# A change to a kernel

A Trainium2 kernel in raw Bass. Each change is traced through the code before it is run; then its result is given, and at the end why.

## The inputs

From the reference program:

~~~python
D_MODEL = 1024
BATCH = 1
SEQ = 512
DEPTH = 2
GRID_W = 64
CTX_LEN = 256
HEAD_DIM = 64
ATTN_HEADS = 8
KV_HEADS = 2
Q_PER_KV = ATTN_HEADS // KV_HEADS
ATTN_WIDTH = ATTN_HEADS * HEAD_DIM
KV_WIDTH = KV_HEADS * HEAD_DIM
WINDOW = 128
BLOCK = 128
FOURIER_GROUPS = 4
FOURIER_GROUP_DIM = 64
FOURIER_WIDTH = FOURIER_GROUPS * FOURIER_GROUP_DIM
CONV_GROUPS = 4
CONV_WIDTH = 256
CONV_TAPS = 3
MIX_WIDTH = ATTN_WIDTH + FOURIER_WIDTH + CONV_WIDTH
PROJ_SIZES = (ATTN_WIDTH, KV_WIDTH, KV_WIDTH, ATTN_WIDTH,
              FOURIER_WIDTH, FOURIER_WIDTH,
              CONV_WIDTH, CONV_WIDTH, CONV_WIDTH, CONV_WIDTH)
PROJ_WIDTH = 2 * ATTN_WIDTH + 2 * KV_WIDTH + 2 * FOURIER_WIDTH + 4 * CONV_WIDTH
ROPE_FREQS = HEAD_DIM // 4
ROPE_BASE = 10000.0
NORM_EPS = 1e-6
A_HEADS = 6
A_PAIRS = ((128, 1), (512, 4), (2048, 16))
B_HEADS = 4
B_QK_DIM = 32
B_V_DIM = 2 * B_QK_DIM
C_HEADS = 6
C_Q_LORA = 256
C_KV_LORA = 128
C_NOPE = 64
C_ROPE = 32
C_V = 64
ROPE_THETA = 10000.0
def setup_inputs(seed=0):
    out = dict(first_inputs(seed))
    for name, value in second_inputs(seed + 1).items():
        if name != "x":
            out[name + "_2"] = value
    return out
def setup_inputs(seed=0):
    import zlib
    import numpy as np
    out = dict(_drawn_inputs(seed))
    spreads = {}
    factors = {'b_mod': 2.918,
     'sink': 8.0,
     'conv_b': 8.0,
     'q_norm_g_2': 8.0,
     'kv_norm_g_2': 8.0,
     'diff_lambda_2': 7.142,
     'subln_g_2': 6.466}
    for name, (base, spread) in spreads.items():
        noise = np.random.default_rng([zlib.crc32(name.encode()), seed]).standard_normal(out[name].shape)
        drawn = base * np.exp(spread * noise) if base else spread * noise
        out[name] = __import__('jax').numpy.asarray(drawn.astype(out[name].dtype))
    for name, factor in factors.items():
        out[name] = (out[name] * factor).astype(out[name].dtype)
    return out
~~~

## The kernel

This version passes the check below. Parts that the changes do not touch are left out, as marked.

~~~python
from contextlib import ExitStack
import numpy as np
import concourse.bass as bass
from concourse import mybir
F32 = mybir.dt.float32
F32R = mybir.dt.float32r
ALU = mybir.AluOpType
ACT = mybir.ActivationFunctionType
AX_X = mybir.AxisListType.X
P = 128
D = 1024
KD = D // P
# ... lines 13 to 21 left out
A_HEADS, B_HEADS, C_HEADS = 6, 4, 6
# ... lines 23 to 60 left out
    for what, a in (("kv", 512), ("uf", 1280), ("gf", 1536), ("zc", 1792), ("bc", 2048), ("cc", 2304), ("gc", 2560)):
# ... lines 62 to 120 left out
class Signal:
    def __init__(self, nc, ctx, seen, name):
        self.sem = ctx.enter_context(nc.semaphore(name))
        self.seen = seen.setdefault(name, {})
        self.count = 0
    def nth(self, key, by=1):
        self.count += by
        self.seen[key] = self.count
        return by
    def name_latest(self, key):
        self.seen[key] = self.count
    def at(self, key):
        return self.seen.get(key, 1)
    def after(self, key):
        return self.sem, self.at(key)
# ... lines 136 to 146 left out
def _constants():
# ... lines 148 to 190 left out
    pick = np.zeros((2, A_HEADS + B_HEADS), f)
    pick[0, :A_HEADS] = 1.0
    pick[1, A_HEADS:] = 1.0
# ... lines 194 to 206 left out
def _program(nc, I, out, seen):
    ctx = ExitStack()
    with ctx:
        base = -(-nc.sbuf_base // 64) * 64
        names = {}
        def at(name, shape, off, dt=F32):
            n = 4 * int(np.prod(shape[1:]))
            assert base + off + n <= nc.sbuf_usable_end, (name, off, n)
            names[name] = (off, n)
            return nc.alloc_sbuf_tensor_at(name, shape, dt, offset=base + off)
# ... lines 217 to 237 left out
        small = put("small", [P, 3, 8])
        sinks = put("sinks", [P, DEPTH * HEADS])
        lam_c = put("lam_c", [P, 2])
        lam = put("lam", [P, 8])
        table = put("table", [BUCKETS + 2, A_HEADS + B_HEADS])
# ... lines 243 to 314 left out
        qa = put("qa", [P, A_HEADS, SEQ], F32R)
        ka = put("ka", [P, 3, SEQ])
        va_at = off
        va = put("va", [P, XT, A_HEADS * VW])
# ... lines 319 to 322 left out
        strips = put("strips", [P, B_HEADS + A_HEADS - 1, SEQ])
# ... lines 324 to 328 left out
        sums = put("sums", [P, 64])
# ... lines 330 to 338 left out
        K_TWICE = [free_rows["hi", 3 + h % 3] for h in range(A_HEADS)]
        K_LOW = [free_rows["lo", 3 + h % 3] for h in range(A_HEADS)]
# ... lines 341 to 371 left out
        rr = at("rr", [A_HEADS + B_HEADS, SEQ + P], uf_at)
# ... lines 373 to 377 left out
        ps = ctx.enter_context(nc.psum_tensor("ps", [P, 8, 512], F32))
        ps_flat = ps[:].rearrange("p b n -> p (b n)")
        row = nc.dram_tensor("bias_row", [A_HEADS + B_HEADS, SEQ + P], F32).ap()
        gate_row = nc.dram_tensor("gate_row", [DEPTH, 2, D], F32).ap()
        scratch = nc.dram_tensor("bias_rows", [A_HEADS + B_HEADS, P * (SEQ + P)], F32).ap()
        s_aot = Signal(nc, ctx, seen, "aot")
        s_b_hi = Signal(nc, ctx, seen, "b_hi")
        s_b_lo = Signal(nc, ctx, seen, "b_lo")
        s_bias_row = Signal(nc, ctx, seen, "bias_row")
        s_bias_rows = Signal(nc, ctx, seen, "bias_rows")
        s_cond = Signal(nc, ctx, seen, "cond")
        s_cond_w = Signal(nc, ctx, seen, "cond_w")
        s_cond_zero = Signal(nc, ctx, seen, "cond_zero")
        s_consts = Signal(nc, ctx, seen, "consts")
        s_conv_gate = Signal(nc, ctx, seen, "conv_gate")
        s_conv_t = Signal(nc, ctx, seen, "conv_t")
        s_cos_again = Signal(nc, ctx, seen, "cos_again")
        s_dve_step = Signal(nc, ctx, seen, "dve_step")
        s_fmix = Signal(nc, ctx, seen, "fmix")
        s_four_out = Signal(nc, ctx, seen, "four_out")
        s_block_f = Signal(nc, ctx, seen, "block_f")
        s_block_hi = Signal(nc, ctx, seen, "block_hi")
        s_block_lo = Signal(nc, ctx, seen, "block_lo")
        s_sum = Signal(nc, ctx, seen, "sum")
        s_piece_hi = Signal(nc, ctx, seen, "piece_hi")
# ... lines 403 to 408 stand in the diff
        s_first_f = Signal(nc, ctx, seen, "first_f")
        s_joined = Signal(nc, ctx, seen, "joined")
        s_fold_in = Signal(nc, ctx, seen, "fold_in")
        s_folded = Signal(nc, ctx, seen, "folded")
        s_wf_neg = Signal(nc, ctx, seen, "wf_neg")
        s_gate_b = Signal(nc, ctx, seen, "gate_b")
        s_gate_row = Signal(nc, ctx, seen, "gate_row")
        s_mod_g = Signal(nc, ctx, seen, "mod_g")
        s_gated = Signal(nc, ctx, seen, "gated")
        s_glu = Signal(nc, ctx, seen, "glu")
        s_hi = Signal(nc, ctx, seen, "hi")
        s_hi_c = Signal(nc, ctx, seen, "hi_c")
        s_ht = Signal(nc, ctx, seen, "ht")
        s_k_hi = Signal(nc, ctx, seen, "k_hi")
        s_k_lo = Signal(nc, ctx, seen, "k_lo")
        s_kr_all = Signal(nc, ctx, seen, "kr_all")
        s_kr_parts = Signal(nc, ctx, seen, "kr_parts")
        s_lam_exp = Signal(nc, ctx, seen, "lam_exp")
        s_lam_sums = Signal(nc, ctx, seen, "lam_sums")
        s_lat = Signal(nc, ctx, seen, "lat")
        s_lat_t = Signal(nc, ctx, seen, "lat_t")
        s_latn = Signal(nc, ctx, seen, "latn")
        s_layer_consts = Signal(nc, ctx, seen, "layer_consts")
        s_ln = Signal(nc, ctx, seen, "ln")
        s_lo = Signal(nc, ctx, seen, "lo")
# ... lines 434 to 444 left out
        s_paired = Signal(nc, ctx, seen, "paired")
# ... lines 446 to 472 left out
        s_scored = Signal(nc, ctx, seen, "scored")
# ... lines 474 to 567 left out
        def strip(head):
            if head < A_HEADS - 1:
                return strips[:, B_HEADS + head, :]
            if head == A_HEADS - 1:
                return strips_g[:, 1, :]
            return strips[:, head - A_HEADS, :]
        SLOT_ORDER = (3, 0, 2, 1)
        EARLY = 8
        EARLY_AT = (0, 1, 2, 3, 4, 0, 2, 4)
        EARLY_AMONG = ((0, 1), (2,), (3,), (4,), (5,), (6,), (7,), ())
        assert len(EARLY_AT) == EARLY
        def units2():
            def unit(kind, h, i, q, k, v, mask, at_col):
                n, w = P * (i + 1), HD if kind == "b" else VW
                return dict(kind=kind, head=h, i=i, n=n, q=q[:, P * i:P * i + P], k=k[:, 0:n], vs=[v[:, j, w * h:w * h + w] for j in range(i + 1)],
                            mask=mask[:, 384 - P * i:SEQ], col=at_col + HD * h, second=False, first=False)
            pairs, others = [], []
            for h in range(B_HEADS):
                for i in SLOT_ORDER:
                    two = [unit("b", h, i, bq[:, 2 * h + m, :], bk[:, 2 * h + m, :], vb, strip(A_HEADS + h), 384) for m in range(2)]
                    two[0]["first"], two[1]["second"] = True, True
# ... lines 589 to 591 left out
            for h in range(A_HEADS):
                others += [unit("a", h, i, qa[:, h, :], K_TWICE[h], va, strip(h), 0) for i in (SLOT_ORDER if h < A_HEADS - 1 else (3, 2, 1, 0))]
            u = [x for two in pairs[:EARLY // 2] for x in two]
            done = 0
            for n, two in enumerate(pairs[EARLY // 2:]):
                upto = (n + 1) * 34 // len(pairs[EARLY // 2:])
# ... lines 598 to 601 left out
            for i, x in enumerate(u):
# ... lines 603 to 606 left out
                x["sum"] = 4 * (dict(a=0, b=A_HEADS, c=A_HEADS + B_HEADS)[x["kind"]] + x["head"]) + x["i"]
            return u, ranks
        N_S, N_T, N_B = 3, 3, 5
        S_BANKS, T_BANKS, OUT_BANKS = (4, 6, 0), (2, 1, 3), (7, 5)
        UNITS, RANKS = units2()
        STEPS = len(UNITS) + N_B - 1
        FROM = N_B
        LOADS_FROM = EARLY + N_B + 1
        def probs_of(i):
            return strips[:, B_HEADS + EARLY_AT[i], :] if i < EARLY else sc2[(i - EARLY) % N_B]
        LAST = len(RANKS) - 1
        SCORED_LAST = {(u["kind"], u["head"]): i for i, u in enumerate(UNITS)}
        def turns(step):
            i = step - (N_B - 1)
            return UNITS[i]["rank"] if 0 <= i < len(UNITS) else None
        turn_step = {turns(step): step for step in range(STEPS)}
        last_of = {}
        for r, i in enumerate(RANKS):
            last_of[UNITS[i]["kind"], UNITS[i]["head"]] = r
        GROUPS, MIXED, group_of = [[]], {}, {}
        for r, i in enumerate(RANKS):
            if len(GROUPS) == 1 and len(GROUPS[0]) == XT or len([q for q in GROUPS[-1] if UNITS[RANKS[q]]["kind"] != "b"]) == XT:
# ... lines 629 to 631 left out
        for g, ranks in enumerate(GROUPS):
            singles = 0
            for r in ranks:
                u = UNITS[RANKS[r]]
# ... lines 636 to 643 left out
            heads = {(UNITS[RANKS[r]]["kind"], UNITS[RANKS[r]]["head"]) for r in ranks if g == 0 or UNITS[RANKS[r]]["kind"] != "b"}
            assert len(heads) == 1
        assert all(len(group) >= XT for group in GROUPS) and len(GROUPS) % 2 == 1 and GROUPS[-1][-1] == LAST
        def pt_place(y, r):
            u, landing = UNITS[RANKS[r]], raw_of((y, "up"))
# ... lines 649 to 655 left out
        def pt_free(r):
            u = UNITS[RANKS[r]]
            if u["kind"] == "b":
                before = [group_of[q] for q in range(r) if UNITS[RANKS[q]]["kind"] == "b" and UNITS[RANKS[q]]["i"] == u["i"]]
# ... lines 660 to 681 left out
        for step in range(STEPS):
# ... lines 683 to 724 left out
        def _(sp):
# ... lines 726 to 728 left out
            for n, (what, _) in enumerate(stream):
# ... lines 730 to 755 left out
                if what == (0, "out", 1, 0):
                    sp.wait_ge(s_bias_row.sem, 16)
                    for h in range(A_HEADS + B_HEADS):
# ... lines 759 to 773 left out
                sp.dma_start(raw_of(what)[:, 0:width(what)], I["tiles"][n, :, 0:width(what)]).then_inc(landed_sems[place[what] % RAW], 16)
                if what == FIRST[3]:
                    sp.dma_start(res_c[:], I["ctx"][0].rearrange("(t p) d -> p t d", p=P)).then_inc(s_x_landed[2].sem, 16)
            for t in range(XT - 1):
                sp.wait_ge(s_x_final.sem, s_x_final.at((2 * DEPTH - 1, t)))
                sp.dma_start(out[0, P * t:P * t + P, :], res[:, t, :]).then_inc(s_stored.sem, 16)
            for half in range(2):
                a = 512 * half
                sp.wait_ge(s_x_final.sem, s_x_final.at((2 * DEPTH - 1, XT - 1, half)))
                sp.dma_start(out[0, P * (XT - 1):P * XT, a:a + 512], res[:, XT - 1, a:a + 512]).then_inc(s_stored.sem, 16)
            sp.wait_ge(s_stored.sem, 16 * (XT + 1))
        @block.gpsimd
        def _(pool):
            pool.memset(ones[:], 1.0).then_inc(s_ones.sem, s_ones.nth(0))
            pool.memset(cond_w[:], 0.0).then_inc(s_cond_zero.sem, s_cond_zero.nth(0))
            pool.memset(wf[:], 0.0).then_inc(s_wf_zero.sem, s_wf_zero.nth(0))
            def tile_lo_part(i, p):
                what, a = splits[i], PIECE * p
                e = min(width(what), a + PIECE)
                if a % HALF == 0:
                    pool.wait_ge(s_tile_hi.sem, s_tile_hi.at((what, a // HALF)))
                pool.tensor_tensor(w_lo[:, i % SPLIT, a:e], raw_of(what)[:, a:e], w_hi[:, i % SPLIT, a:e].bitcast(F32),
                                   ALU.subtract).then_inc(s_tile_lo.sem, s_tile_lo.nth((what, p)))
                s_tile_lo.name_latest(what)
            def ctx_lo(l, k):
# ... lines 799 to 804 stand in the diff
                    pool.wait_ge(s_proj.sem, s_proj.at((y, "a", 5)))
                pool.wait_ge(s_scores.sem, s_scores.at((y, SCORED_LAST["c", 3 + h] if h < 3 else SCORED_LAST["a", h - 3])))
                for half in range(2):
                    pool.tensor_copy(K_TWICE[h][HD * half:HD * half + HD, :], ka[own, c, :]).then_inc(s_k_twice.sem, s_k_twice.nth((y, h)))
                    pool.wait_ge(s_k_twice.sem, s_k_twice.at((y, h)))
                for half in range(2):
                    pool.tensor_tensor(K_LOW[h][HD * half:HD * half + HD, :], ka[own, c, :], K_TWICE[h][own, :].bitcast(F32),
                                       ALU.subtract).then_inc(s_k_low.sem, s_k_low.nth((y, h)))
                    pool.wait_ge(s_k_low.sem, s_k_low.at((y, h)))
            def second_keys(l):
                pool.wait_ge(s_rows_read.sem, s_rows_read.at(l))
                pool.wait_ge(s_roped.sem, s_roped.at((l, 4)))
                pool.wait_ge(s_proj.sem, s_proj.at((l, ("kv",), 0, 1)))
                pool.wait_ge(s_k_lo.sem, s_k_lo.at((l, 0)))
                for half in range(2):
                    pool.tensor_copy(k_twice[HD * half:HD * half + HD, 1, :], k1[HD:P, :]).then_inc(s_pool_k_hi.sem, s_pool_k_hi.nth(l))
                    pool.wait_ge(s_pool_k_hi.sem, s_pool_k_hi.at(l))
                for half in range(2):
                    pool.tensor_tensor(k_lo[1][HD * half:HD * half + HD, :], k1[HD:P, :], k_twice[HD:P, 1, :].bitcast(F32),
                                       ALU.subtract).then_inc(s_pool_k_lo.sem, s_pool_k_lo.nth(l))
                    pool.wait_ge(s_pool_k_lo.sem, s_pool_k_lo.at(l))
            def head_parts(l, h):
                b, n = HD * (h // 4), TOK if l < DEPTH - 1 else SEQ
                pool.wait_ge(s_scores.sem, s_scores.at((l, len(units1(l)) // HEADS * (h - 1) - 1)))
                pool.tensor_copy(q_parts[b:b + HD, h % 2, 0:n], q1[b:b + HD, h % 4, 0:n]).then_inc(s_pool_q_hi.sem, s_pool_q_hi.nth((l, h)))
# ... lines 830 to 847 left out
            for i, what in enumerate(splits):
# ... lines 849 to 851 left out
                    for k in range(KD):
                        ctx_lo(1, k)
                if what[1:] in (("out", 0, 1), ("out", 0, 0), ("out", 1, 0)):
                    pool.wait_ge(s_tile_lo.sem, s_tile_lo.at(splits[i - 1]))
                if what[1:] == ("out", 0, 1):
                    second_keys(what[0])
                    for n, c in enumerate(SIDES):
                        head_parts(what[0], 2 + n)
                        side_parts(what[0], c)
                    if what[0] > 0:
                        head_parts(what[0], 6)
                        head_parts(what[0], 7)
                if what == (0, "out", 0, 0):
                    head_parts(0, 6)
                if what == (0, "out", 1, 0):
                    head_parts(0, 7)
                if what[1:] == ("o", 0, 0):
                    R = slice(HD, QC)
                    pool.wait_ge(s_kr_parts.sem, s_kr_parts.at(what[0]))
                    pool.wait_ge(s_tile_lo.sem, s_tile_lo.at(splits[i - 1]))
                    pool.tensor_tensor(kc[R, 0, :], qr[R, 1, :], tmp_c[R, 1, :], ALU.add).then_inc(s_kr_all.sem, s_kr_all.nth((what[0], 0)))
                    pool.wait_ge(s_kr_all.sem, s_kr_all.at((what[0], 0)))
                    for h in range(1, C_HEADS):
                        pool.tensor_copy(kc[R, h, :], kc[R, 0, :]).then_inc(s_kr_all.sem, s_kr_all.nth((what[0], h)))
# ... lines 876 to 885 stand in the diff
                    for j in range(PLAIN, FC):
                        for name in ("A11", "A12", "A22"):
                            hi, lo = piece_of(what[0], j, name)
                            pool.wait_ge(s_piece_hi.sem, s_piece_hi.at(((what[0], "ff", j), name)))
                            pool.tensor_tensor(lo, quad_of(what[0], j, name), hi.bitcast(F32),
                                               ALU.subtract).then_inc(s_pool_piece.sem, s_pool_piece.nth(((what[0], "ff", j), name)))
            pool.memset(eps_c[:], LN_EPS).then_inc(s_eps.sem, s_eps.nth(0))
        @block.scalar
        def _(act):
            todo = list(splits)
            def split_next(halves=(0, 1)):
                if not todo:
                    return
                what = todo[0]
                i = split_at[what]
                for n in halves:
                    if n == 0:
                        if what[1] == "down" and what[2] < PLAIN:
                            act.wait_ge(s_product.sem, s_product.at((what[0], FC - PLAIN + what[2], "P2")))
                        elif i >= SPLIT:
                            act.wait_ge(s_mm.sem, s_mm.at(("tile", splits[i - SPLIT])))
                        wait_landed(act, what)
                    a, b = HALF * n, min(HALF * n + HALF, width(what))
                    if a < b:
# ... lines 910 to 993 left out
            def exp1(y, units, i):
                u, buf = units[i], slots(y)[0][:, i % EARLY1, 0:P * len(units[i]["vs"]) + 1]
                act.wait_ge(s_scored.sem, s_scored.at((y, i)))
                act.activation(buf, buf, ACT.Exp, bias=small[:, 0, i % 8:i % 8 + 1], scale=-1.0,
                               accum_out=small[:, 1, i % 8:i % 8 + 1]).then_inc(s_probs.sem, s_probs.nth((y, i)))
# ... lines 999 to 1081 left out
            for l in range(DEPTH):
# ... lines 1083 to 1162 left out
                for j in range(2):
                    if j == 1:
                        act.wait_ge(s_mod.sem, s_mod.at(("sum", 5 + 2 * l)))
# ... lines 1166 to 1192 left out
                                   ACT.Copy).then_inc(s_four_out.sem, s_four_out.nth((l, c, "ctx")))
# ... lines 1194 to 1278 left out
            for l in range(DEPTH):
# ... lines 1280 to 1315 left out
                act.wait_ge(s_bias_rows.sem, 16 * (A_HEADS + B_HEADS))
# ... lines 1317 to 1319 left out
                for h in range(B_HEADS):
                    load_strip(A_HEADS + h, s_strips_b)
# ... lines 1322 to 1337 left out
                def exp2(i):
                    u = UNITS[i]
                    p_ = probs_of(i)[:, 0:u["n"]]
                    act.wait_ge(s_scored.sem, s_scored.at((y, i)))
                    if u["kind"] == "b":
                        total = small[:, 1, i % 8:i % 8 + 1] if u["second"] else sums[:, u["sum"]:u["sum"] + 1]
                        act.activation(p_, p_, ACT.Exp, bias=small[:, 0, i % 8:i % 8 + 1], scale=-1.0,
                                       accum_out=total).then_inc(s_probs.sem, s_probs.nth((y, i)))
                    else:
                        act.activation(p_, p_, ACT.Exp, bias=small[:, 0, i % 8:i % 8 + 1], scale=-1.0).then_inc(s_probs.sem, s_probs.nth((y, i)))
                act.wait_ge(s_lam_sums.sem, s_lam_sums.at(y))
                act.activation(lam[:, 2:4], lam[:, 0:2], ACT.Exp).then_inc(s_lam_exp.sem, s_lam_exp.nth(y))
                for i in range(EARLY - 4):
                    exp2(i)
                split_next()
                for t in range(XT):
                    exp2(EARLY - 4 + t)
# ... lines 1355 to 1371 left out
                exp2(EARLY)
                for step in range(FROM, STEPS):
                    r = turns(step)
                    if r is not None:
                        if not copied_by_vector(r):
# ... lines 1377 to 1379 left out
                            act.activation(pt_place(y, r), ps[:, TURNED["unit", r], 0:UNITS[RANKS[r]]["n"]], ACT.Copy).then_inc(s_pt.sem, s_pt.nth((y, r)))
                    if step == FROM:
                        exp2(EARLY + 1)
                    if EARLY + 2 <= step < len(UNITS):
                        exp2(step)
                    if LOADS_FROM <= step < LOADS_FROM + A_HEADS:
# ... lines 1386 to 1469 left out
        def _(pe):
# ... lines 1471 to 1504 left out
            def add_up(n, b):
# ... lines 1506 to 1508 left out
                m.then_inc(s_mod.sem, s_mod.nth(("sum", n)))
                emptied[b] = s_mod_in.after(("sum", n))
# ... lines 1511 to 1684 left out
            for l in range(DEPTH):
# ... lines 1686 to 1691 left out
                def rows_ready(k, part):
                    if (k, part) in lo_seen:
                        return
                    lo_seen.add((k, part))
# ... lines 1696 to 1731 left out
                if l == 0:
# ... lines 1733 to 1736 left out
                    pe.matmul(ps[0:A_HEADS + B_HEADS, 6, :], table[:], hot[:, 0:SEQ], start=True, stop=True)
                    pe.matmul(ps[0:A_HEADS + B_HEADS, 7, 0:P], table[:], hot[:, SEQ:SEQ + P], start=True, stop=True).then_inc(s_rr_mm.sem, s_rr_mm.nth(0))
# ... lines 1739 to 1815 left out
                    pe.wait_ge(s_four_out.sem, s_four_out.at((l, 1, c) if part == 0 else (l, c, "ctx")))
# ... lines 1817 to 1880 left out
            for l in range(DEPTH):
# ... lines 1882 to 1943 left out
                def score(i):
                    u, b = UNITS[i], S_BANKS[i % N_S]
# ... lines 1946 to 2006 left out
                for i in range(EARLY, EARLY + 2):
# ... lines 2008 to 2026 left out
                def mix(g):
                    kinds = {UNITS[RANKS[r]]["kind"] for r in GROUPS[g]}
                    pe.wait_ge(*emptied[OUT_BANKS[g % 2]])
                    emptied[OUT_BANKS[g % 2]] = s_o_out.after((y, g))
                    if "c" in kinds:
                        pe.wait_ge(s_proj.sem, s_proj.at((y, "vc", XT - 1)))
                        pe.wait_ge(s_vc_ones.sem, s_vc_ones.at(y))
                    if "a" in kinds:
                        pe.wait_ge(s_va_ones.sem, s_va_ones.at(y))
                    for r in GROUPS[g]:
                        u, (b, a), turned = UNITS[RANKS[r]], MIXED[r], pt_place(y, r)
                        if copied_by_vector(r):
                            pe.wait_ge(s_pt_b.sem, s_pt_b.at((y, r)))
                        else:
                            pe.wait_ge(s_pt.sem, s_pt.at((y, r)))
                        for j, v in enumerate(u["vs"]):
                            for half in (0, HD):
                                m = pe.matmul(ps[half:half + HD, b, a:a + v.shape[1]], turned[:, P * j + half:P * j + half + HD], v,
                                              start=j == 0, stop=j == len(u["vs"]) - 1)
                    m.then_inc(s_mixed.sem, s_mixed.nth((y, g)))
                for i in range(EARLY + 2, EARLY + N_S):
                    score(i)
                for step in range(FROM, STEPS):
                    if EARLY + N_S <= step < len(UNITS):
                        score(step)
                    r = turns(step)
                    if r is not None:
                        if r - 2 in (group[-1] for group in GROUPS):
# ... lines 2055 to 2061 stand in the diff
                        emptied[b] = s_pt_b.after((y, r)) if copied_by_vector(r) else s_pt.after((y, r))
                        for j in range(len(UNITS[i]["vs"])):
                            m = pe.transpose(ps[:, b, P * j:P * j + P], probs_of(i)[:, P * j:P * j + P], ident[:])
                        m.then_inc(s_turned.sem, s_turned.nth((y, r)))
                    if step in turn_at:
                        turn_chunk(turn_at[step], TURNED["chunk", turn_at[step]])
                for kh in (0, 1):
                    w = both_parts(begin((y, "o", 0, kh)), lambda r: r.rearrange("p (k c) -> p k c", k=4))
                    for t in range(XT):
                        if kh == 0:
                            pe.wait_ge(*emptied[4 + t])
                            emptied[4 + t] = s_resid.after((y, 1, 0, t))
                        for k in range(4):
                            need((y, "o", 0, kh), 512 * (k + 1))
                            if t == 0:
                                pe.wait_ge(s_lo.sem, s_lo.at((y, "m", CHUNKS[4 * kh + k])))
                            m = mm3(ps[:, 4 + t, :], both_parts(G, lambda r: r[:, 4 * kh + k, P * t:P * t + P]),
                                    both_parts(w, lambda r: r[:, k, :]), kh == 0 and k == 0, kh == 1 and k == 3)
                            if kh == 0 and t == 0 and k == 0:
                                mix(len(GROUPS) - 1)
                        m.then_inc(s_mm.sem, s_mm.nth((y, "o", 0, t) if kh else (y, "o part", 0, t)))
                        if kh == 0 and t > 0:
                            turn_chunk(REST[t - 1], t - 1)
                    left((y, "o", 0, kh))
                ws = []
# ... lines 2087 to 2198 left out
        def _(dve):
            V = nc.vector
            def step(ins):
                ins.then_inc(s_dve_step.sem, s_dve_step.nth("latest"))
                dve.wait_ge(s_dve_step.sem, s_dve_step.count)
# ... lines 2204 to 2209 left out
            def attend(y, units, first):
                s_, t_, width, (n_s, n_t, n_o, n_b) = slots(y)
                def scored(i):
# ... lines 2213 to 2216 left out
                    V.tensor_tensor_reduce(s_[:, i % n_b, 0:n], ps_flat[:, o0 + CTX:o0 + CTX + n], u["mask"], 1.0,
                                           u["sink"], ALU.add, ALU.min,
                                           small[:, 0, i % 8:i % 8 + 1]).then_inc(s_scored.sem, s_scored.nth((y, i)))
                def divide(i):
                    dve.wait_ge(s_probs.sem, s_probs.at((y, i)))
                    V.reciprocal(small[:, 2, i % 8:i % 8 + 1], small[:, 1, i % 8:i % 8 + 1]).then_inc(s_recip.sem, s_recip.nth((y, i)))
                def rows_out(i):
# ... lines 2224 to 2226 left out
                    V.tensor_scalar(units[i]["out"], ps_flat[:, o0:o0 + HD], small[:, 2, i % 8:i % 8 + 1], None,
                                    ALU.mult).then_inc(s_o_out.sem, s_o_out.nth((y, i)))
                for i in range(EARLY1):
                    scored(i)
                    first(i)
                for p in range(len(units) // 2):
                    for i in (2 * p + EARLY1, 2 * p + EARLY1 + 1):
                        if i < len(units):
                            dve.wait_ge(s_turned.sem, s_turned.at((y, i - n_b)))
                            scored(i)
# ... lines 2237 to 2242 left out
            def weigh(m):
# ... lines 2244 to 2251 left out
                for k in range(4):
                    for h in range(2):
# ... lines 2254 to 2257 left out
                        else:
                            dve.wait_ge(s_weigh.sem, s_weigh.at((what, k - 1, h) if k else (WEIGHED[m - 1], 3, h)))
                            V.scalar_tensor_tensor(to[:], w, by, to[:], ALU.mult, ALU.add).then_inc(s_weigh.sem, s_weigh.nth((what, k, h)))
                if kh == 1:
                    turned = raw_of(what)
                    if n >= 2:
                        dve.wait_ge(s_mod.sem, s_mod.at(("sum", n - 2)))
# ... lines 2265 to 2267 left out
                    for h in range(2):
                        dve.wait_ge(s_weigh.sem, s_weigh.at((what, "turned", h)))
                        V.tensor_reduce(row_sums[n % 2][:, h, :], turned[:, 512 * h:512 * h + 512].rearrange("p (m i) -> p m i", i=32),
                                        AX_X, ALU.add).then_inc(s_weigh.sem, s_weigh.nth((what, "summed", h)))
                s_weigh.name_latest(what)
            def summed_in(n):
                wl, jb = BLOCKS[n]
                at_l, *key, c = SUM_KEY[n]
                dve.wait_ge(s_mod.sem, s_mod.at(("sum", n)))
# ... lines 2277 to 2280 left out
                for q in range(4):
                    at_q = slice(32 * q, 32 * q + 32)
                    V.tensor_tensor(mod[at_q, :, 4 * jb:4 * jb + 4],
                                    ps[at_q, sum_bank(n), 256:288].rearrange("p (s c q) -> p q s c", s=2, q=4)[:, q, :, :],
                                    vec_t[at_q, VB[wl]["b_mod"] + 4 * jb:VB[wl]["b_mod"] + 4 * jb + 4].unsqueeze(1).broadcast_to((32, 2, 4)),
                                    ALU.add).then_inc(s_mod_in.sem, s_mod_in.nth(("sum", n)))
            def scale_and_shift(l):
                g = vec_t[:, VB[l]["g_pre"]:VB[l]["g_pre"] + KD]
                for s in range(2):
                    V.scalar_tensor_tensor(mod_a[:, s, :], mod[:, s, KD:2 * KD], 1.0, g, ALU.add, ALU.mult).then_inc(s_mod_in.sem, s_mod_in.nth((l, "all")))
                dve.wait_ge(s_mod_in.sem, s_mod_in.at((l, "all")))
            def pre_var(l, t):
                dve.wait_ge(s_ssq.sem, s_ssq.at((l, "pre", t)))
                V.tensor_scalar(ssq[:, 8 + t:9 + t], ssq[:, 8 + t:9 + t], 1.0 / D, EPS, ALU.mult, ALU.add).then_inc(s_var.sem, s_var.nth((l, "pre", t)))
# ... lines 2295 to 2304 left out
            def first_in(i):
                j = FIRST[i][2]
                dve.wait_ge(s_mod.sem, s_mod.at(FIRST[i]))
                V.tensor_tensor(mod[:, :, 2 * j:2 * j + 2], ps[:, ROW_BANK[i], 256:260].rearrange("p (c s) -> p s c", s=2),
                                vec_t[:, VB[0]["b_mod"] + 2 * j:VB[0]["b_mod"] + 2 * j + 2].unsqueeze(1).broadcast_to((P, 2, 2)),
                                ALU.add).then_inc(s_mod_in.sem, s_mod_in.nth((0, "row", i)))
                if i % 2 == 1:
# ... lines 2312 to 2314 left out
                    V.scalar_tensor_tensor(mod_a[:, :, k:k + 2], mod[:, :, KD + k:KD + k + 2], 1.0, g, ALU.add,
                                           ALU.mult).then_inc(s_mod_in.sem, s_mod_in.nth((0, i // 2)))
                    dve.wait_ge(s_mod_in.sem, s_mod_in.at((0, i // 2)))
            def first_shift(m):
                for k in (2 * m, 2 * m + 1):
# ... lines 2320 to 2322 left out
                    V.tensor_scalar(tmp_n[:, k % 3, :], ps[:, k % 2, :], mod_a[:, 0, k:k + 1], mod[:, 0, k:k + 1],
                                    ALU.mult, ALU.add).then_inc(s_mod_x.sem, s_mod_x.nth((0, k)))
# ... lines 2325 to 2328 left out
            def first_square(t, landed_at):
                src = res[:, t, :] if t < XT else res_c[:, t - XT, :]
                dve.wait_ge(s_x_landed[landed_at].sem, 16)
                step(V.tensor_tensor_reduce(xn[:, t, :], src, src, 1.0, 0.0, ALU.mult, ALU.add, ssq[:, 8 + t:9 + t]))
# ... lines 2333 to 2336 left out
            def first_var(key, t0, n, others):
                for t in others:
                    dve.wait_ge(s_ssq.sem, s_ssq.at((0, "pre", t)))
                V.tensor_scalar(ssq[:, 8 + t0:8 + t0 + n], ssq[:, 8 + t0:8 + t0 + n], 1.0 / D, EPS, ALU.mult,
                                ALU.add).then_inc(s_var.sem, s_var.nth((0, "pre", key)))
# ... lines 2342 to 2359 left out
            for l in range(DEPTH):
# ... lines 2361 to 2363 left out
                if l == 0:
# ... lines 2365 to 2368 left out
                    V.tensor_scalar(rr[:], ps_flat[0:A_HEADS + B_HEADS, 6 * 512:6 * 512 + SEQ + P], -1.0, None, ALU.mult).then_inc(s_rr.sem, s_rr.nth(0))
# ... lines 2370 to 2377 left out
                def folds():
                    dve.wait_ge(s_fold_in.sem, s_fold_in.at(l))
                    dve.wait_ge(s_mm.sem, s_mm.at((l, ("uf",), 1, 0)))
                    V.tensor_tensor(fold_x[:, 1, :], ps[:, 6, :], fold_x[:, 0, :], ALU.add).then_inc(s_folded.sem, s_folded.nth((l, 0)))
# ... lines 2382 to 2386 left out
                def rope(i):
# ... lines 2388 to 2391 left out
                    V.tensor_tensor(x_, x_, tmp_p[:, i % 2, 0:SEQ], ALU.add).then_inc(s_roped.sem, s_roped.nth((l, i)))
# ... lines 2393 to 2453 left out
                for c in range(2):
                    tap = [vec_t[:, cw + 2 * j + c:cw + 2 * j + c + 1] for j in range(3)]
                    for part in range(parts):
                        a, n = (0, SEQ) if part == 0 else (SEQ, CTX)
                        z, o = cz[:, c, a:a + n], conv_y[:, a:a + n]
                        step(V.tensor_scalar(o, z, tap[1], vec_t[:, bias + c:bias + c + 1], ALU.mult, ALU.add))
                        step(V.scalar_tensor_tensor(o[:, 1:n], z[:, 0:n - 1], tap[0], o[:, 1:n], ALU.mult, ALU.add))
                        step(V.scalar_tensor_tensor(o[:, 0:n - 1], z[:, 1:n], tap[2], o[:, 0:n - 1], ALU.mult, ALU.add))
# ... lines 2462 to 2466 left out
                dve.wait_ge(s_mod_in.sem, s_mod_in.at(("sum", (5, 7)[l])))
# ... lines 2468 to 2498 left out
                if l + 1 < DEPTH:
                    dve.wait_ge(s_mod_in.sem, s_mod_in.at(("sum", 5)))
                    scale_and_shift(l + 1)
                def post_var(t):
                    dve.wait_ge(s_ssq.sem, s_ssq.at((l, "post", t)))
                    V.tensor_scalar(ssq[:, t:t + 1], ssq[:, t:t + 1], 1.0 / D, EPS, ALU.mult, ALU.add).then_inc(s_var.sem, s_var.nth((l, "post", t)))
                def post_norm(t):
# ... lines 2506 to 2512 left out
                    V.tensor_tensor(x_, x_, y1[:, t, :], ALU.add).then_inc(s_x_final.sem, s_x_final.nth((l, t)))
# ... lines 2514 to 2552 left out
            for l in range(DEPTH):
                y = DEPTH + l
                dve.wait_ge(s_ssq.sem, s_ssq.at((y, "c", 7)))
                step(V.tensor_scalar(ssq[:, 0:4], ssq[:, 0:4], 1.0 / 256, EPS, ALU.mult, ALU.add))
                V.tensor_scalar(ssq[:, 4:8], ssq[:, 4:8], 1.0 / 128, EPS, ALU.mult, ALU.add).then_inc(s_var.sem, s_var.nth((y, "c")))
# ... lines 2558 to 2578 left out
                for i in range(3):
                    b = (5, 7, 0)[i]
                    dve.wait_ge(s_lat_t.sem, s_lat_t.at((y, i)))
                    gain = LG + 2 * l + i if i < 2 else LG + 4 + l
                    V.tensor_scalar(tmp_c[:, i % 2, :], ps[:, b, :], vec_t[:, gain:gain + 1], None, ALU.mult).then_inc(s_lat.sem, s_lat.nth((y, i)))
                    dve.wait_ge(s_lat.sem, s_lat.at((y, i)))
                    hi, lo = (cq_hi[:, i, :], cq_lo[:, i, :]) if i < 2 else (ckv_hi[:], ckv_lo[:])
                    lo_part(lo, tmp_c[:, i % 2, :], hi, (y, "c", i), (y, "c", i))
                dve.wait_ge(s_lo.sem, s_lo.at((y, "c", 2)))
                dve.wait_ge(s_layer_consts.sem, s_layer_consts.at(y))
                for i in range(2):
                    m = V.tensor_tensor_reduce(dlam[:, 64 * i:64 * i + 32], dlam[:, 64 * i:64 * i + 32], dlam[:, 64 * i + 32:64 * i + 64],
                                               1.0, 0.0, ALU.mult, ALU.add, lam[:, i:i + 1])
                    if i == 0:
                        step(m)
                m.then_inc(s_lam_sums.sem, s_lam_sums.nth(y))
                def scored(i):
                    u = UNITS[i]
                    n = u["n"]
                    dve.wait_ge(s_scores.sem, s_scores.at((y, i)))
                    V.tensor_tensor_reduce(probs_of(i)[:, 0:n], ps[:, S_BANKS[i % N_S], 0:n], u["mask"], 1.0, 3.0e38, ALU.add, ALU.min,
                                           small[:, 0, i % 8:i % 8 + 1]).then_inc(s_scored.sem, s_scored.nth((y, i)))
                def pair(i):
                    u = UNITS[i]
# ... lines 2603 to 2609 stand in the diff
                for i in range(4):
                    scored(i)
                dve.wait_ge(s_lam_exp.sem, s_lam_exp.at(y))
                step(V.scalar_tensor_tensor(lam[:, 4:5], lam[:, 3:4], lam[:, 2:3], lam_c[:, 0:1], ALU.subtract, ALU.add))
                for i in range(4, EARLY):
                    if i > 4:
                        dve.wait_ge(s_paired.sem, s_paired.at((y, (1, 3, 5)[i - 5])))
                    scored(i)
                    pair(2 * (i - 4) + 1)
                R = slice(HD, QC)
                for g, n in ((0, P), (1, QC)):
                    dve.wait_ge(s_rot.sem, s_rot.at((y, g)))
                    step(V.tensor_tensor(tmp_c[0:n, g, :], ps[0:n, ROTB[g], :], sin2[0:n, :], ALU.mult))
                    V.tensor_tensor(qr[0:n, g, :], qr[0:n, g, :], cos2[0:n, :], ALU.mult).then_inc(s_kr_parts.sem, s_kr_parts.nth(y))
                    dve.wait_ge(s_kr_parts.sem, s_kr_parts.count)
                    for h in range(4 * g, 4 if g == 0 else C_HEADS):
                        own = slice(32 * (h % 4), 32 * (h % 4) + 32)
                        V.tensor_tensor(qc[R, h, :], qr[own, g, :], tmp_c[own, g, :], ALU.add).then_inc(s_roped.sem, s_roped.nth((y, g)))
                def sub_norm(st):
                    o = ao[:, :, 384:640].rearrange("p t (h d) -> p t h d", d=HD)
                    sq = sq_b[:].rearrange("p (t h) d -> p t h d", t=XT)
                    if st == B_DONE + 1:
                        dve.wait_ge(s_o_out.sem, s_o_out.at((y, max(group_of[last_of["b", h]] for h in range(B_HEADS)))))
                        step(V.tensor_tensor(sq, o, o, ALU.mult))
                    if st == B_DONE + 2:
                        step(V.tensor_reduce(ssq[:, 0:16], sq_b[:], AX_X, ALU.add))
                        V.tensor_scalar(ssq[:, 0:16], ssq[:, 0:16], 1.0 / HD, 1e-5, ALU.mult, ALU.add).then_inc(s_var.sem, s_var.nth((y, "sub")))
                    if st == STEPS:
# ... lines 2638 to 2643 left out
                def rows_out2(r):
# ... lines 2645 to 2648 left out
                    singles = [] if g == 0 else [q for q in GROUPS[g] if UNITS[RANKS[q]]["kind"] == "b"]
                    u = [UNITS[RANKS[q]] for q in GROUPS[g] if q not in singles][0]
                    w = HD if g == 0 else VW
                    rows = ps[:, b, 0:XT * w].rearrange("p (i d) -> p i d", d=w)
                    s0 = u["sum"] - u["i"]
                    totals = recips[:, s0:s0 + XT].unsqueeze(2)
                    if g == 0:
                        step(V.reciprocal(totals, sums[:, s0:s0 + XT].unsqueeze(2)))
                    for q in singles:
                        x = UNITS[RANKS[q]]
                        V.reciprocal(recips[:, x["sum"]:x["sum"] + 1], sums[:, x["sum"]:x["sum"] + 1]).then_inc(s_b_recip.sem, s_b_recip.nth((y, q)))
                    dve.wait_ge(s_mixed.sem, s_mixed.at((y, g)))
                    if g > 0:
                        step(V.reciprocal(totals, rows[:, :, HD:VW]))
                    m = V.tensor_tensor(ao[:, :, u["col"]:u["col"] + HD], rows[:, :, 0:HD], totals.broadcast_to((P, XT, HD)), ALU.mult)
                    for q in singles:
                        m.then_inc(s_rows_part.sem, s_rows_part.nth((y, q)))
                        x = UNITS[RANKS[q]]
                        dve.wait_ge(s_b_recip.sem, s_b_recip.at((y, q)))
                        m = V.tensor_scalar(ao[:, x["i"], x["col"]:x["col"] + HD], ps[:, b, MIXED[q][1]:MIXED[q][1] + HD],
                                            recips[:, x["sum"]:x["sum"] + 1], None, ALU.mult)
                    m.then_inc(s_o_out.sem, s_o_out.nth((y, g)))
                for st in range(EARLY, STEPS):
                    if st - 2 == EARLY + 1:
                        pair(st - 2)
                    if turns(st) is not None and turns(st) >= 4:
                        rows_out2(turns(st) - 4)
# ... lines 2676 to 2682 stand in the diff
                            dve.wait_ge(s_causal.sem, s_causal.at(y))
                        if u["kind"] == "a":
                            dve.wait_ge(s_strips.sem, s_strips.at(y))
                        scored(st)
                    if EARLY + 1 < st - 2 < len(UNITS) and UNITS[st - 2]["second"]:
                        pair(st - 2)
                    sub_norm(st)
                    if st - 3 in turn_at:
                        k = turn_at[st - 3]
                        dve.wait_ge(s_kr_all.sem, s_kr_all.at((y, C_HEADS - 1)))
                        lo_part(g_lo[:, CHUNKS.index(k), :], ps[:, TURNED["chunk", k], :], g_hi[:, CHUNKS.index(k), :], (y, "m", k), (y, "m", k))
                for k in [turn_at[s] for s in sorted(turn_at) if s + 3 >= STEPS]:
                    lo_part(g_lo[:, CHUNKS.index(k), :], ps[:, TURNED["chunk", k], :], g_hi[:, CHUNKS.index(k), :], (y, "m", k), (y, "m", k))
                assert B_DONE + 2 < STEPS
                for r in range(LAST - 3, LAST + 1):
                    rows_out2(r)
                sub_norm(STEPS)
                for n, k in enumerate(REST):
                    lo_part(g_lo[:, CHUNKS.index(k), :], ps[:, n % 4, :], g_hi[:, CHUNKS.index(k), :], (y, "m", k), (y, "m", k))
                def residual(n, ch, t, key, bank, counted=True):
                    dve.wait_ge(s_mm.sem, s_mm.at(key))
                    x_ = res[:, t, 512 * ch:512 * ch + 512]
                    V.scalar_tensor_tensor(x_, x_, ALPHA, ps[:, bank, :], ALU.mult, ALU.add).then_inc(s_resid.sem, s_resid.nth((y, n, ch, t)))
                    if counted:
                        dve.wait_ge(s_resid.sem, s_resid.at((y, n, ch, t)))
                        step(V.bn_stats(bn[:, t, ch, :], x_))
                def statistics(n, t):
                    step(V.bn_aggr(mean_var[:, t, :], bn[:, t, :, :].rearrange("p c s -> p (c s)")))
                    V.tensor_scalar(ssq[:, t:t + 1], mean_var[:, t, 1:2], LN_EPS, None, ALU.add).then_inc(s_var.sem, s_var.nth((y, n, t)))
                def norm(n, w, done, t):
                    dve.wait_ge(s_ln.sem, s_ln.at((y, n)))
                    if (n, l) == (2, DEPTH - 1) and t < XT - 1:
                        dve.wait_ge(s_root.sem, s_root.at((y, n, t)))
                        step(V.scalar_tensor_tensor(res[:, t, :], res[:, t, :], centre[:, t, 1:2], w[:, 0, :], ALU.add, ALU.mult))
# ... lines 2717 to 2719 left out
                    if (n, l, t) == (2, DEPTH - 1, XT - 1):
                        for half in range(2):
                            c = slice(512 * half, 512 * half + 512)
                            V.scalar_tensor_tensor(res[:, t, c], res[:, t, c], rstd[:, t:t + 1], w[:, 1, c], ALU.mult,
                                                   ALU.add).then_inc(done.sem, done.nth((y, t, half)))
                    else:
                        V.scalar_tensor_tensor(res[:, t, :], res[:, t, :], rstd[:, t:t + 1], w[:, 1, :], ALU.mult,
                                               ALU.add).then_inc(done.sem, done.nth((y, t)))
# ... lines 2728 to 2749 left out
                def first_sums(j):
# ... lines 2751 to 2754 left out
                    V.tensor_tensor(ps[:, SUM_BANK["S1"], :], quad_of(y, j, "A21"), quad_of(y, j, "A22"), ALU.add).then_inc(s_sum.sem, s_sum.nth((what, "S1")))
# ... lines 2756 to 2767 left out
                def joined(j, name, to, product, bank, other):
                    dve.wait_ge(s_product.sem, s_product.at((y, j, product)))
                    V.tensor_tensor(to, ps[:, bank, 0:QUARTER], other, ALU.add).then_inc(s_joined.sem, s_joined.nth((y, j, name)))
# ... lines 2771 to 2887 left out
    seen = {}
# ... lines 2889 to 2894 left out
~~~

## The check

Each version is built for the chip and then run in the instruction-level simulator with its race detector on. The run must end, and the outputs must be finite and agree with the reference within bounds. A version can fail by a data race, a semaphore race, a deadlock, NaN or inf, wrong values, a read of memory that it has not written, or a refusal by the build. The simulator fills memory that was never written with NaN and refuses most reads of bytes that still belong to an earlier tile.

## Change 1, to the kernel above

~~~diff
--- before.py
+++ after.py
@@ -403,6 +403,8 @@
         s_piece_lo = Signal(nc, ctx, seen, "piece_lo")
         s_pool_piece = Signal(nc, ctx, seen, "pool_piece")
         s_product = Signal(nc, ctx, seen, "product")
+        s_ratio = Signal(nc, ctx, seen, "ratio")
+        s_pool_paired = Signal(nc, ctx, seen, "pool_paired")
         s_b_recip = Signal(nc, ctx, seen, "b_recip")
         s_rows_part = Signal(nc, ctx, seen, "rows_part")
         s_pt_b = Signal(nc, ctx, seen, "pt_b")
@@ -799,6 +801,17 @@
                 pool.wait_ge(s_hi_c.sem, s_hi_c.at((l, k)))
                 pool.tensor_tensor(h_lo[:, k, SEQ:], tmp_x[l][:, k, :], h_hi[:, k, SEQ:].bitcast(F32),
                                    ALU.subtract).then_inc(s_lo_c.sem, s_lo_c.nth((l, k)))
+            SECONDS = [x for x in range(EARLY, len(UNITS)) if UNITS[x]["second"]]
+            SOON_PAIRS = [x for x in SECONDS if x < 26]
+            LATE_PAIRS = [x for x in SECONDS if x >= 26]
+            def keys_behind(h):
+                scored = SCORED_LAST["c", 3 + h] if h < 3 else SCORED_LAST["a", h - 3]
+                return max(x for x in LATE_PAIRS if x <= max(scored, LATE_PAIRS[0]))
+            def pool_pair(y, x):
+                n = UNITS[x]["n"]
+                pool.wait_ge(s_ratio.sem, s_ratio.at((y, x)))
+                pool.scalar_tensor_tensor(probs_of(x)[:, 0:n], probs_of(x)[:, 0:n], small[:, 2, x % 8:x % 8 + 1], probs_of(x - 1)[:, 0:n],
+                                          ALU.mult, ALU.add).then_inc(s_pool_paired.sem, s_pool_paired.nth((y, x)))
             def two_keys(y, h):
                 own, c = slice(HD * (h % 2), HD * (h % 2) + HD), h // 2
                 if h == 0:
@@ -876,10 +889,15 @@
                     pool.wait_ge(s_kr_all.sem, s_kr_all.at((what[0], C_HEADS - 1)))
                     pool.wait_ge(s_mm.sem, s_mm.at((what[0], "vc", XT - 1)))
                     pool.memset(vc[:].rearrange("p t (h d) -> p (t h) d", d=VW)[:, :, HD:VW], 1.0).then_inc(s_vc_ones.sem, s_vc_ones.nth(what[0]))
+                    for x in SOON_PAIRS:
+                        pool_pair(what[0], x)
                 if what[1:] == ("o", 0, 1):
                     pool.wait_ge(s_tile_lo.sem, s_tile_lo.at(splits[i - 1]))
-                    for h in range(A_HEADS):
-                        two_keys(what[0], h)
+                    for x in LATE_PAIRS:
+                        pool_pair(what[0], x)
+                        for h in range(A_HEADS):
+                            if keys_behind(h) == x:
+                                two_keys(what[0], h)
                 for p in range(-(-width(what) // PIECE)):
                     tile_lo_part(i, p)
                 if what[1:] == ("ff", PLAIN - 1):
@@ -2055,7 +2073,10 @@
                             mix(group_of[r - 2])
                         i, b = RANKS[r], TURNED["unit", r]
                         if UNITS[i]["second"]:
-                            pe.wait_ge(s_paired.sem, s_paired.at((y, i)))
+                            if i > EARLY:
+                                pe.wait_ge(s_pool_paired.sem, s_pool_paired.at((y, i)))
+                            else:
+                                pe.wait_ge(s_paired.sem, s_paired.at((y, i)))
                         else:
                             pe.wait_ge(s_probs.sem, s_probs.at((y, i)))
                         pe.wait_ge(*emptied[b])
@@ -2603,7 +2624,13 @@
                     n, ratio = u["n"], small[:, 2, i % 8:i % 8 + 1]
                     dve.wait_ge(s_probs.sem, s_probs.at((y, i)))
                     step(V.reciprocal(ratio, small[:, 1, i % 8:i % 8 + 1]))
-                    step(V.tensor_scalar(ratio, ratio, sums[:, u["sum"]:u["sum"] + 1], lam[:, 4:5], ALU.mult, ALU.mult))
+                    m = V.tensor_scalar(ratio, ratio, sums[:, u["sum"]:u["sum"] + 1], lam[:, 4:5], ALU.mult, ALU.mult)
+                    if i > EARLY:
+                        m.then_inc(s_ratio.sem, s_ratio.nth((y, i)))
+                    else:
+                        step(m)
+                    if i > EARLY:
+                        return
                     V.scalar_tensor_tensor(probs_of(i)[:, 0:n], probs_of(i)[:, 0:n], ratio, probs_of(i - 1)[:, 0:n],
                                            ALU.mult, ALU.add).then_inc(s_paired.sem, s_paired.nth((y, i)))
                 dve.wait_ge(s_strips_b.sem, s_strips_b.at(y))
@@ -2676,7 +2703,7 @@
                     if st < len(UNITS):
                         u = UNITS[st]
                         if st >= EARLY + N_B and UNITS[st - N_B]["first"]:
-                            dve.wait_ge(s_paired.sem, s_paired.at((y, st - N_B + 1)))
+                            dve.wait_ge(s_pool_paired.sem, s_pool_paired.at((y, st - N_B + 1)))
                         elif st >= EARLY + N_B:
                             dve.wait_ge(s_turned.sem, s_turned.at((y, UNITS[st - N_B]["rank"])))
                         if u["kind"] == "c":
~~~

### Trace

1. Hunks in order.
 - Two signals, `ratio` and `pool_paired`, are added.
 - Pool gains `SECONDS`, `SOON_PAIRS`, `LATE_PAIRS`, `keys_behind` and `pool_pair`. They touch sc2 slots through `probs_of`, and column x%8 of `small[:, 2]`.
 - At tile ("o",0,0) Pool runs the soon pairs after the vc memset. At ("o",0,1) it runs the late pairs with `two_keys` interleaved.
 - PE waits on `s_pool_paired` instead of `s_paired` for units above 8.
 - DVE `pair` stops after the ratio for those units and increments `s_ratio`.
 - DVE slot reuse waits on `s_pool_paired`.

2. Unit numbering. `pairs` holds 16 couples, and the first four fill units 0 to 7. The printed `pair(EARLY + 1)` makes unit 9 a second. With `upto=(n+1)*34//12` the counts of other units placed are 2,5,8,11,14,17,19,22,25,28,31,34. The placement lines are left out; couple first, then others, agrees with unit 9. The couples then begin at 8,12,17,22,27,32,37,41,46,51,56,61. The seconds are 9,13,18,23 | 28,33,38,42,47,52,57,62, so 26 splits them four and eight. Unit 8 is a first, so `i > EARLY` covers every second in `SECONDS`, and only 1,3,5,7 stay on `s_paired`.

3. Does Pool read finished data? DVE waits `s_probs.at((y, i))`, steps the reciprocal, then `m.then_inc(s_ratio.sem, s_ratio.nth((y, i)))`. ACT writes unit x-1 before unit x in its strict FIFO, and the s_probs count for x comes after both increments. Pool waits for the ratio with `pool.wait_ge(s_ratio.sem, s_ratio.at((y, x)))`. So both probability rows and the scalar are complete before the Pool read, through DVE's wait. For x=9: slots 1 and 0, scalar column 1. For x=62: slots 4 and 3, column 6. The formula and in-place output are those of the old DVE instruction, so the values agree.

4. Can DVE overwrite a ratio that Pool still reads? The column repeats after eight units, for example 33 after 9 and 42 after 18; 47 and 23 share column 7. At st=x+4, unit st-5=x-1 is a first, so DVE waits `s_pool_paired.at((y, x))`. A second sharing the column is paired at st of at least x+10. For x=9 the wait is at st=13 and column 1 is rewritten at st=35. For x=62 the wait is at st=66, which still lies below 80 units. The reuse is closed by that moved wait.

5. Can a slot be overwritten early? `probs_of(st)` reuses the slot of st-5. If st-5 is a first, its only reader beyond ACT is Pool's pair of st-4, which the changed wait names. At st=13 this is pair 9; at st=66 it is pair 62. If st-5 is a second, DVE waits `s_turned`, and PE turned it only after `s_pool_paired`. The accumulators in `small[:, 1]` are read by DVE's stepped reciprocal before any later `scored` releases ACT to rewrite them. PE's read of the paired row follows its own `s_pool_paired` wait. Nothing unordered appears here.

6. Is the operand legal on Pool? All three tensors lie in SBUF as float32, the scalar is a [P,1] float32 column, and the Pool engine does elementwise work on its own partitions. The Trainium skill's GPSIMD page forbids PSUM there, and none is used. It warns that consecutive Pool instructions do not synchronise the Q7 cores. Here each core reads partitions it owns, written by ACT and DVE behind a semaphore, so that warning does not bite. Whether this exact opcode is accepted on Pool, the Trainium skill does not say.

7. Do soon pairs block? Pool reaches them after `s_kr_parts`, `s_kr_all` and `s_mm (y,"vc",XT-1)`. DVE gives `kr_parts` before its st loop. PE's vc matmuls are not among the printed lines of the step loop, so they fall before it. DVE's first wait on Pool is at st=13. PE's step 13 turns unit 9 and can be met once Pool runs. No cycle is visible.

8. Do the late pairs block? Pool must first do `tile_lo_part` of ("o",0,0), which needs ACT's `s_tile_hi`. Pair 28 is first demanded at DVE st=32 and PE step 32. ACT's printed `split_next()` stands before its step loop, but which tile it takes, and the split calls of the left out lines, cannot be seen. Before the change the same Pool position had to be reached by the first `two_keys` use, at a-head 0's score near unit 50, so the requirement moves earlier by some 18 steps. This is a remaining uncertainty, not a shown cycle.

9. Do `two_keys` and late pairs lock each other? Taking c as 24 units and then a as 24, the last scored units are c3 35, c4 43, c5 49, a0 55, a1 63, a2 67. `keys_behind` gives 33,42,47,52,62,62. First uses of keys 0 to 5 are about 50,58,64,68,72,76.
 - Key 0 after pair 33 waits for score 35. PE's score at step 35 precedes that step's turn of unit 31, so all it needs is pair 28. Fine.
 - Pair 52 needs DVE `scored(54)`, hence key 0 for a-head 0: already issued after pair 33.
 - Pair 57 needs score 59, hence key 1: issued after 42.
 - Pair 62 needs score 64, hence key 2: issued after 47.
 - Keys 4 and 5 wait for scores 63 and 67. PE at step 67 has turned up to unit 62 at step 66, which pair 62 satisfies.
 Every wait looks backward, at the first, middle and last trip. The h==0 wait `s_proj.at((y, "a", 5))` now also precedes pair 38. Its writer is left out; no printed step-loop matmul projects a.

10. Does any other wait lose its increment? `s_paired` now counts four per phase, and the printed early waits name 1,3,5, still incremented. A left out wait naming a later unit would fall to the default 1; none is printed. At the end of a phase, PE's chain covers the last Pool pair, so the next phase's reuse of `small` and sc2 follows it. Two semaphores more cause no visible limit.

11. Weighing. The riskiest new access is Pool's in-place read and write of sc2 rows with the ratio column. DVE's `s_pool_paired` wait at st=x+4 closes it against reuse, and PE's wait closes it against early reading. The residual risk is a slot cycle through ACT's unseen tile splits at step 32, then an unlisted use of `s_paired`. Neither is shown by printed code, so a pass is forecast.

Verdict before the run: it passes the check (chance of passing: 77 in 100).

### Result

The version was refused by the build.

~~~text
ValueError: I-1059: Engine Pool is invalid for TensorScalarPtr instruction. Must be DVE. A scalar_tensor_tensor runs only on the Vector engine (DVE), and the compiler refuses the program. Use nc.vector.scalar_tensor_tensor
  line 2920, in kernel: _program(nc, aps, y, seen)
  line 787, in _program: @block.gpsimd
  line 893, in _: pool_pair(what[0], x)
  line 813, in pool_pair: pool.scalar_tensor_tensor(probs_of(x)[:, 0:n], probs_of(x)[:, 0:n], small[:, 2, x % 8:x % 8 + 1], probs_of(x - 1)[:, 0:n],
~~~

## Trying a fix

The message refuses `pool.scalar_tensor_tensor` in `pool_pair` at line 813, reached from `pool_pair(what[0], x)` at line 893: this form of TensorScalarPtr must run on DVE. The change moved the pair formula from DVE `pair` to Pool and kept its opcode. Step 6 checked memory and dtypes but left the opcode open. The first soon pair, 9, stops the build. `LATE_PAIRS` uses the same helper, and no other printed Pool line uses the opcode. The repair must compute row times ratio plus the previous row on Pool. Two `tensor_tensor` instructions do it, a form that Pool already uses in `tile_lo_part`; spreading the ratio column with `broadcast_to` avoids a pointer scalar. The add reads the product, so it needs a wait on the product's own increment. Mending the helper serves all twelve pairs.

~~~diff
--- before.py
+++ after.py
@@ -811,6 +811,9 @@
                 n = UNITS[x]["n"]
                 pool.wait_ge(s_ratio.sem, s_ratio.at((y, x)))
-                pool.scalar_tensor_tensor(probs_of(x)[:, 0:n], probs_of(x)[:, 0:n], small[:, 2, x % 8:x % 8 + 1], probs_of(x - 1)[:, 0:n],
-                                          ALU.mult, ALU.add).then_inc(s_pool_paired.sem, s_pool_paired.nth((y, x)))
+                pool.tensor_tensor(probs_of(x)[:, 0:n], probs_of(x)[:, 0:n], small[:, 2, x % 8:x % 8 + 1].broadcast_to((P, n)),
+                                   ALU.mult).then_inc(s_pool_paired.sem, s_pool_paired.nth((y, x, "scaled")))
+                pool.wait_ge(s_pool_paired.sem, s_pool_paired.at((y, x, "scaled")))
+                pool.tensor_tensor(probs_of(x)[:, 0:n], probs_of(x)[:, 0:n], probs_of(x - 1)[:, 0:n],
+                                   ALU.add).then_inc(s_pool_paired.sem, s_pool_paired.nth((y, x)))
             def two_keys(y, h):
                 own, c = slice(HD * (h % 2), HD * (h % 2) + HD), h // 2
~~~

Both instructions are elementwise `tensor_tensor` on SBUF, which Pool already runs. Each pair now counts two increments, but `(y, x)` names the second, so PE and DVE still wait for the finished row, and no space is added. The result is the same product and sum. The refusal may have hidden a deadlock: late pairs stand behind ACT's splits at left-out lines, and a left-out wait may name a later `s_paired` key. A pass is still more likely. Chance of passing: 72 in 100.

The patched version failed with a data race.

~~~text
RaceCondition: Serialization hazard (Pool instruction with Q7 core 4 reading SBUF partitions 64-79 then Pool instruction with Q7 core 0 reading SBUF partitions 64-79): the earlier instruction is Pool instruction #272 and engine Pool is only synchronized with Pool instructions through #271 when the current instruction issues; two Q7 cores both reading, or both writing, the same 16 SBUF partitions at the same time can corrupt data and hang the Pool engine (seen on trn2 hardware). Make the Pool engine wait for the earlier instruction's completion before it issues the current one.
Earlier instruction:
I-1106 :  PL TensorTensor wait:S[pool_paired]>=15 out=[dt.float32@sc2_4_149_set:[[512, 128], [1, 256]]] in=[dt.float32@sc2_4_149_set:[[512, 128], [1, 256]], dt.float32@sc2_3_148_set:[[512, 128], [1, 256]]] op=AluOpType.add  update:S[pool_paired]++1
Current instruction:
[cut]
~~~

### A second try, on top of the first

The first fault is gone: the build accepts the pair and the run got past the refusal; another fault shows. The count `pool_paired` >=15 is 2*7+1, so I-1106 is the add of the eighth second, 42 by the trace's numbering, in sc2 slots 4 and 3, over partitions 0 to 127. Its core 4 reads 64-79. The current instruction's text is cut, but by step 9 `keys_behind` puts key 1 after pair 42. `two_keys` starts there with `ka[own, c, :]`, whose `own` begins at 64, so core 0 reads 64-79. The change put `two_keys` behind pairs without a completion wait; key 3 after pair 52 has the same slip. `two_keys` already waits after each of its own instructions. A wait at the end of `pool_pair` covers both and everything behind the soon pairs.

~~~diff
--- before.py
+++ after.py
@@ -816,4 +816,5 @@
                 pool.tensor_tensor(probs_of(x)[:, 0:n], probs_of(x)[:, 0:n], probs_of(x - 1)[:, 0:n],
                                    ALU.add).then_inc(s_pool_paired.sem, s_pool_paired.nth((y, x)))
+                pool.wait_ge(s_pool_paired.sem, s_pool_paired.at((y, x)))
             def two_keys(y, h):
                 own, c = slice(HD * (h % 2), HD * (h % 2) + HD), h // 2
~~~

Pool now issues key 1 and key 3 only after the add ahead of them has finished, and `two_keys` ends in a wait of its own, so the next pair is clear too. The wait names an increment that Pool has just issued, so it adds no cycle and changes no count. The run reached pair 42, past the feared step 32 in the first phase. What remains is a left-out reader or a later phase. Chance of passing: 84 in 100.

The patched version passed the check.

The run confirms both edits together: the pairs stay on Pool, and the race is gone (not run on a chip). The patch cures both faults. The wait in `pool_pair` follows all twelve pairs, though by the trace's numbering only 42 and 52 stand directly before a key starting at partition 64. It gives up Pool overlap behind the others; by the rule a wait before `two_keys(what[0], h)` would do, though that was not run. The pair numbers rest on left-out placement lines, and key 1 as the second instruction is inferred from the order of the code, since its text is cut from the message.

## Why change 1 failed

Two rules decide the case. The build accepts `scalar_tensor_tensor` on DVE only; this rule comes from the build's message, and the old kernel kept to it by forming the pair as `V.scalar_tensor_tensor` in DVE's `pair`.

The second rule is the Q7 one. In a Pool compute instruction the cores are counted from the start partition of the operand, so an instruction that starts at partition 64 gives core 0 the partitions that a full-height one gives core 4. Two cores must not both read, or both write, the same 16 partitions at the same time. The Trainium skill's GPSIMD page says that consecutive Pool instructions are no barrier between the cores. Before the change, `two_keys` stood behind `pool.wait_ge(s_tile_lo.sem, s_tile_lo.at(splits[i - 1]))` and behind its own waits, so no full-height Pool instruction was open when an odd key began.

On a chip. The build refuses this version, so no program exists and nothing reaches a chip.

The trace in hindsight. Step 6 went wrong. It asked whether the operation is legal on Pool, left the exact opcode open, and judged by memory, dtype and partitions. The opcode was never entered in the weighing of step 11, which named only the in-place access, a slot cycle and `s_paired`.

In the printed code before the change every Pool compute call is `memset`, `tensor_copy` or `tensor_tensor`, while each `scalar_tensor_tensor` is written `V.`. The change was the first in the printed code to put this form on Pool, a sign that deserved a large share of the doubt, though not proof.

Step 6 also let the Q7 warning go because each core reads partitions it owns. That holds for one full-height instruction, but not for the pair followed by an odd key whose `own` starts at 64. Step 9 placed keys 1 and 3 behind pairs 42 and 52 and looked only for cycles. The unit numbers rest on an assumed layout; the second message's slots, width and count agree with them for pair 42. The patched version passed, so the slot cycle feared in step 8 did not appear.

To carry over. When a change moves an instruction to another engine, check that the engine accepts that very opcode, apart from its operands. A `scalar_tensor_tensor` moved from DVE to Pool is refused by the build. On Pool, also compare the start partitions of the operands of neighbouring instructions: where they differ so that two different cores would both read, or both write, the same 16 partitions, or one would read what the other wrote, the later instruction needs a wait or an explicit drain that covers the completion of the earlier one.
